# A change to a kernel

A Trainium2 kernel in raw Bass. Each change is traced through the code before it is run; then its result is given, and at the end why.

## The inputs

From the reference program:

~~~python
D_MODEL = 1024
BATCH = 1
SEQ = 1024
DEPTH = 2
DEC_BATCH = 1
DEC_SEQ = 32
PAST_LEN = 512
CHUNK = 64
CONV_W = 4
A_HEADS = 8
A_DK = 128
A_DV = 128
A_QK = A_HEADS * A_DK
A_VW = A_HEADS * A_DV
A_CONV_CH = 2 * A_QK + A_VW
B_HEADS = 16
B_HD = 64
B_W = B_HEADS * B_HD
BAND_CHUNKS = 8
BAND_ROWS = BAND_CHUNKS * CHUNK
MAX_REL = 128
C_HEADS = 8
C_DK = 128
C_DV = 256
C_QK = C_HEADS * C_DK
C_VW = C_HEADS * C_DV
GATE_RANK = 16
GATE_TAU = 16.0
GLA_BLOCK = 16
MEM_LEN = 256
M_HEADS = 4
M_HD = 128
M_W = M_HEADS * M_HD
EPS = 1e-6
L0_SPLITS = (A_CONV_CH, A_HEADS, A_HEADS, A_VW, B_W, B_W, B_W, B_W)
L1_SPLITS = (C_QK, C_QK, C_VW, GATE_RANK, C_VW)
L0_IN = sum(L0_SPLITS)
L1_IN = sum(L1_SPLITS)
kernel_name = 'hybrid_streaming_encoder_step'
~~~

The reference program's inputs, by name, type and shape:

~~~text
x_prompt: float32 [1, 1024, 1024]
x_sample: float32 [1, 32, 1024]
mem_prompt: float32 [1, 256, 1024]
state_l0_gdn_conv: float32 [1, 3, 3072]
state_l0_gdn: float32 [1, 8, 128, 128]
cache_l0_band_k: float32 [1, 512, 16, 64]
cache_l0_band_v: float32 [1, 512, 16, 64]
cache_l0_mem_k: float32 [1, 256, 4, 128]
cache_l0_mem_v: float32 [1, 256, 4, 128]
state_l1_gla: float32 [1, 8, 128, 256]
cache_l1_mem_k: float32 [1, 256, 4, 128]
cache_l1_mem_v: float32 [1, 256, 4, 128]
l0_norm_g: float32 [1024]
l0_w_in: float32 [1024, 8208]
l0_conv_w: float32 [4, 3072]
l0_a_log: float32 [8]
l0_dt_bias: float32 [8]
l0_a_onorm_g: float32 [128]
l0_b_q_g: float32 [64]
l0_b_k_g: float32 [64]
l0_b_rel_bias: float32 [16, 257]
l0_w_out: float32 [2048, 1024]
l0_mnorm_g: float32 [1024]
l0_mem_norm_g: float32 [1024]
l0_w_mkv: float32 [1024, 1024]
l0_mk_g: float32 [128]
l0_w_mq: float32 [1024, 1024]
l0_mq_g: float32 [128]
l0_w_mo: float32 [512, 1024]
l1_norm_g: float32 [1024]
l1_w_in: float32 [1024, 6160]
l1_w_gate_up: float32 [16, 1024]
l1_gate_bias: float32 [1024]
l1_c_onorm_g: float32 [256]
l1_w_out: float32 [2048, 1024]
l1_mnorm_g: float32 [1024]
l1_mem_norm_g: float32 [1024]
l1_w_mkv: float32 [1024, 1024]
l1_mk_g: float32 [128]
l1_w_mq: float32 [1024, 1024]
l1_mq_g: float32 [128]
l1_w_mo: float32 [512, 1024]
~~~

## The kernel

This version passes the check below. Parts that the changes do not touch are left out, as marked.

~~~python
import math
from contextlib import ExitStack
import concourse.bass as bass
from concourse import mybir
F32 = mybir.dt.float32
ACT = mybir.ActivationFunctionType
ALU = mybir.AluOpType
AX = mybir.AxisListType
ds = bass.ds
D = 1024
KD = D // 128
NP, NS = 1024, 32
NTOK = NP + NS
TILES = 9
PAD = TILES * 128
CHUNK = 64
# ... lines 17 to 22 left out
NEG = -1e30
# ... lines 24 to 38 left out
def load_ahead(sp, loads):
    for buf, src, loaded in loads:
        sp.dma_start(buf, src).then_inc(loaded, 16)
# ... lines 42 to 56 left out
def turn_input(nc, ident, ones, eps, x_in, xT, gain, hT, ahead):
    with ExitStack() as ctx:
        def sb(n, shape):
            return ctx.enter_context(nc.sbuf_tensor("turn_" + n, shape, F32))
# ... lines 61 to 76 left out
        with nc.Block() as block:
# ... lines 78 to 108 left out
            def _(act):
                act.dma_start(g[:, :], gain.rearrange("(k p) -> p k", p=128), allow_slow_non_contiguous=True).then_inc(g_ld, 16)
                act.preload_act_table_set("natural_log_exp_and_others")
                def turned(t):
# ... lines 113 to 115 left out
                    act.activation(xT[:, :, cols(t)], TX[:, t % 2, :, 0:rows(t)], ACT.Copy).then_inc(x_act, 1)
                act.wait_ge(consts, 1)
                for t in range(TILES):
# ... lines 119 to 125 left out
                    act.activation(rs[0:r, t:t + 1], rs[0:r, t:t + 1], ACT.Exp, scale=-0.5).then_inc(rs_ok, 1)
# ... lines 127 to 130 left out
            def _(pool):
                pool.memset(ident[:, :], 0.0).then_inc(cleared, 1)
# ... lines 133 to 157 left out
H_A = 8
GC = 384
LEVELS = 6
# ... lines 161 to 165 left out
def gdn(nc, ident, ones, eps, hT, W, w_ld, w_in, conv_w, conv_state, a_log, dt_bias, onorm_g, state_in,
        gate_rows, o_dram, conv_p, conv_s, state_p, state_s, mem, mem_layers, mem_T, xT, xT_dram, OF, S3, ahead):
    with ExitStack() as ctx:
        def sb(name, shape):
            return ctx.enter_context(nc.sbuf_tensor("gdn_" + name, shape, F32))
# ... lines 171 to 175 left out
        causal = sb("causal", [128, 128])
        level = sb("level", [128, LEVELS, 128])
# ... lines 178 to 181 left out
        U = sb("U", [128, 3, 3 + NP + 3 + CHUNK])
        zraw = sb("zraw", [128, NTOK])
        conv = sb("conv", [128, 3, NP + 3 + CHUNK])
        act3 = sb("act3", [128, 3, PAD])
        zs = xT[:, 7, 0:NTOK]
        GB = sb("GB", [128, PAD])
        EG = sb("EG", [128, PAD])
        dec = xT[:, 0, :].rearrange("p (t n) -> p t n", n=128)
# ... lines 190 to 195 stand in the diff
        KR = xT[:, 4, :].rearrange("p (t n) -> p t n", n=128)
        KE = xT[:, 5, :].rearrange("p (t n) -> p t n", n=128)
        KZ = sb("KZ", [128, 2, TILES, 128])
# ... lines 199 to 202 left out
        tap = sb("tap", [128, NP + 3 + CHUNK])
        cwv = sb("cwv", [128, 7])
        Ub = sb("Ub", [128, 2, 128])
        S, Sn = S3[:, 0:2, :], S3[:, 2, :]
# ... lines 207 to 210 left out
        gn = sb("gn", [128, TILES])
        kss, qss, kin, rk, cc, negc, epsq = (sb(n, [128, TILES]) for n in ("kss", "qss", "kin", "rk", "cc", "negc", "epsq"))
# ... lines 213 to 216 left out
        P3 = ctx.enter_context(nc.psum_tensor("gdn_P3", [128, 3, 512], F32))
        X3 = ctx.enter_context(nc.psum_tensor("gdn_X3", [128, 3, 512], F32))
# ... lines 219 to 236 left out
        p_step, tok_done, st_g, x_st, o_padded = sem("p_step"), sem("tok_done"), sem("st_g"), sem("x_st"), sem("o_padded")
# ... lines 238 to 241 left out
        gb_ld = sem("gb_ld")
# ... lines 243 to 248 left out
        next_g, diffs, dec_ok = sem("next_g"), sem("diffs"), sem("dec_ok")
        kk_done, qk_done, at_ok, qk_ok = sem("kk_done"), sem("qk_done"), sem("at_ok"), sem("qk_ok")
        masked, tt_ok, tm_ok = sem("masked"), sem("tt_ok"), sem("tm_ok")
        v_done, v_out, x_done = sem("v_done"), sem("v_out"), sem("x_done")
# ... lines 253 to 263 left out
        FILL_NEXT = {"turn": 8, "k": 4, "q": 4, "qk": 3, "v": 3, "level": 3, "chain": 2, "ws": 2, "su": 1}
        FILL_LAST = {"turn": 4, "k": 4, "q": 4, "qk": 3, "v": 3, "level": 2, "chain": 2, "ws": 2, "su": 0}
        PROJ_ENDS = [8 * (m + 1) for m in range(12)]
        MEM_ENDS = [16 * x + 12 + 4 * m for x in range(4) for m in range(2)]
        def places(fill):
            def steps_at(place, n=0):
# ... lines 270 to 274 left out
                if place == "level":
                    return at + fill["level"] * n
                at += fill["level"] * LAST + fill["chain"]
                return at + (fill["ws"] + fill["su"]) * n
# ... lines 279 to 284 stand in the diff
            return col[:, 3 * g:3 * g + 3].unsqueeze(2).broadcast_to([128, 3, 128])
        def chunk(c):
            t, a = (c // 2, c % 2)
            return t, a, slice(64 * a, 64 * a + 64), slice(64 - 64 * a, 128 - 64 * a)
# ... lines 289 to 294 stand in the diff
                def load_w(n, j, col):
# ... lines 296 to 301 stand in the diff
                    sp.dma_start(state_s[ds(h, 1), :, :].rearrange("o d v -> d (o v)"), Sn[:, :]).then_inc(st_s, 16)
                def store_tails(h):
                    sp.wait_ge(tail_out, h + 1)
                    for j in (1, 2, 0):
                        col = h * 128 + 1024 * j
                        sp.dma_start(conv_p[:, ds(col, 128)], tailsT[3 * j:3 * j + 3, :]).then_inc(st_tail, 16)
                        sp.dma_start(conv_s[:, ds(col, 128)], tailsT[9 + 3 * j:12 + 3 * j, :]).then_inc(st_tail, 16)
                def store_out(h):
                    sp.wait_ge(o_fin, h * 3 + 3)
                    sp.dma_start(o_dram[ds(h * 128, 128), 0:NP], OF[:, 0:NP]).then_inc(st_o, 16)
                    sp.dma_start(o_dram[ds(h * 128, 128), NP:NTOK], OF[:, NP:NTOK]).then_inc(st_o, 16)
# ... lines 313 to 329 left out
                sp.dma_start(alog[:, :], a_log.unsqueeze(1)).then_inc(ld_small, 16)
                sp.dma_start(dtb[:, :], dt_bias.unsqueeze(1)).then_inc(ld_small, 16)
                sp.dma_start(onorm[:, :], onorm_g.unsqueeze(1)).then_inc(ld_small, 16)
# ... lines 333 to 339 left out
                for k in range(KD):
                    sp.dma_start(xT_dram[128 * k:128 * k + 128, :], xT[:, k, 0:NTOK]).then_inc(x_st, 16)
                sp.dma_start(sall[:, :, :], state_in.rearrange("h d v -> d h v")).then_inc(ld_state, 16)
                next_w(0, 0)
                next_w(0, 1)
                sp.wait_ge(d_step, 5)
# ... lines 346 to 351 stand in the diff
                for l in range(2):
                    for m in range(2):
                        sp.dma_start(mem_T[l].rearrange("(k p) t -> p k t", p=128)[:, :, 128 * m:128 * m + 128],
# ... lines 355 to 358 left out
                with sp.Fori(1, H_A - 1) as h:
# ... lines 360 to 401 left out
            def _(pe):
# ... lines 403 to 440 left out
                def head(h, more, before):
# ... lines 442 to 454 left out
                    for g in range(3):
                        for t in range(3):
                            c = 384 * g + 128 * t
                            mm = pe.transpose(X3[:, g, 128 * t:128 * t + 128], act3[:, 1, c:c + 128], ident[:, :])
                        mm.then_inc(k_turn, 1)
                    wait(pe, o_add, h * TILES)
                    for g in range(3):
# ... lines 462 to 470 stand in the diff
                    for g in range(3):
                        pe.wait_ge(k_rows, h * 3 + g + 1)
                        for t in range(3):
                            c = 384 * g + 128 * t
                            mm = pe.transpose(X3[:, g, 128 * t:128 * t + 128], act3[:, 0, c:c + 128], ident[:, :])
                        mm.then_inc(q_turn, 1)
                    fill(FILL["qk"])
                    for g in range(3):
                        pe.wait_ge(q_sq, h * 3 + g + 1)
                        for t in range(3):
                            c = 384 * g + 128 * t
                            mm = pe.matmul(X3[:, g, 128 * t:128 * t + 128], act3[:, 1, c:c + 128], act3[:, 0, c:c + 128],
# ... lines 483 to 486 left out
                    for g in range(3):
                        pe.wait_ge(qk_ok, h * 3 + g + 1)
                        for t in range(3):
                            c = 384 * g + 128 * t
                            mm = pe.transpose(X3[:, g, 128 * t:128 * t + 128], act3[:, 2, c:c + 128], ident[:, :])
                        mm.then_inc(v_turn, 1)
                    pe.wait_ge(tails_ok, h * 2 + 2)
                    pe.transpose(X3[0:18, 2, GC:GC + 128], tails[:, :], ident[:, :]).then_inc(v_turn, 1)
                    for l in range(1, LEVELS):
                        for g in range(3):
# ... lines 497 to 504 stand in the diff
                            pe.wait_ge(v_out, h * 15 + 3 * (l - 1) + g + 1)
                            if l == 1:
                                pe.wait_ge(vb_ok, h * 3 + g + 1)
# ... lines 508 to 515 stand in the diff
                    for g in range(3):
                        pe.wait_ge(tt_ok, h * 18 + 3 * LAST + g + 1)
                        for t in range(3 * g, 3 * g + 3):
                            mm = pe.matmul(P3[:, g, 128 * (t - 3 * g):128 * (t - 3 * g) + 128], KE[:, t, :], TT[:, t, :],
                                           start=True, stop=True)
                        mm.then_inc(w_done, 1)
                        for t in range(3 * g, 3 * g + 3):
                            mm = pe.matmul(X3[:, g, 128 * (t - 3 * g):128 * (t - 3 * g) + 128], TT[:, t, :], VB[:, t, :],
# ... lines 524 to 529 left out
                    for c in range(N):
                        t, a, P, _ = chunk(c)
# ... lines 532 to 548 left out
                        pe.matmul(X3[:, 2, 0:128], KZ[:, a, t, :], Ub[:, t % 2, :], start=True, stop=True).then_inc(su_done, 1)
                        if ends_tile(c):
# ... lines 551 to 554 left out
                            pe.matmul(P3[:, t % 2, 0:128], QK[:, t, :], Ub[:, t % 2, :], start=True, stop=True).then_inc(o_done, 1)
# ... lines 556 to 591 left out
                for q, (row, p0) in enumerate(((G, 0), (beta, 32), (eg, 0), (egl, 0))):
                    for t in range(TILES):
                        c = (q * TILES + t) * H_A
                        bank = pb if p0 else px
                        mm = pe.transpose(bank[:, c:c + H_A], row[:, 128 * t:128 * t + 128], ident[p0:p0 + H_A, p0:p0 + H_A])
                mm.then_inc(tok_done, 1)
                first_tile(8)
# ... lines 599 to 605 stand in the diff
            @block.scalar
            def _(act):
                def proj_copy(n, m):
# ... lines 609 to 613 left out
                    else:
# ... lines 615 to 620 left out
                        if c0 + w > NP:
                            w = NP - c0
                            act.activation(dst[:, 0:w], pj[:, m % 2, 0:w], ACT.Copy)
                            dst = U[:, j, 6 + NP:6 + NTOK]
                            act.activation(dst, pj[:, m % 2, w:w + NS], ACT.Copy).then_inc(proj_out, 1)
                            return
                    act.activation(dst, pj[:, m % 2, 0:w], ACT.Copy).then_inc(proj_out, 1)
                def mem_copy(i):
# ... lines 629 to 632 left out
                        act.wait_ge(tails_ok, H_A * 2)
                    else:
                        act.wait_ge(mk_st[m], 16 * x)
# ... lines 636 to 642 stand in the diff
                    FILL = FILL_NEXT if more else FILL_LAST
                    steps_at = places(FILL)
                    def jobs(steps):
# ... lines 646 to 650 left out
                    def silu_of(j, sem, value):
                        act.wait_ge(sem, value)
                        act.activation(act3[:, j, 0:NP], conv[:, j, 0:NP], ACT.Silu).then_inc(silu, 1)
                        act.activation(act3[:, j, NP:CW], conv[:, j, NP + 3:], ACT.Silu).then_inc(silu, 1)
# ... lines 655 to 676 left out
                    for g in range(3):
                        act.wait_ge(q_turn, h * 3 + g + 1)
                        for t in range(3):
                            s = act.activation(VV[:, 3 * g + t, :], X3[:, g, 128 * t:128 * t + 128], ACT.Square,
                                               accum_out=qss[:, 3 * g + t:3 * g + t + 1])
                        s.then_inc(q_sq, 1)
                    act.preload_act_table_set("natural_log_exp_and_others")
                    wait(act, vb_ok, h * 3)
# ... lines 685 to 691 stand in the diff
                    for l in range(1, LEVELS):
                        for g in range(3):
# ... lines 694 to 700 stand in the diff
                        act.activation(WQ[:, 3 * g:3 * g + 3, 0:4:3, :],
                                       P3[:, g, 0:GC].rearrange("p (t s n) -> p t s n", t=3, s=2), ACT.Copy).then_inc(w_out, 1)
                    jobs(steps_at("chain", 0))
                    act.wait_ge(q_sq, h * 3 + 3)
                    for c in range(N):
                        t, a, P, X = chunk(c)
                        act.wait_ge(ws_done, h * N + c + 1)
                        act.activation(OI[P, t, :], X3[X, c % 2, 0:128], ACT.Copy).then_inc(inter_ok, 1)
                        jobs(steps_at("chain", c + 1) - FILL["su"])
                        if c % 2 == 0 and c:
                            u = t - 1
                            act.wait_ge(o_add, h * TILES + u + 1)
                            act.activation(VV[:, u, :], OI[:, u, :], ACT.Square, accum_out=oss[:, u:u + 1]).then_inc(o_sq, 1)
                        if c in (8, 14):
# ... lines 715 to 718 left out
                            act.activation(rs[:, 3 * g:3 * g + 3], rs[:, 3 * g:3 * g + 3], ACT.Exp, scale=-0.5).then_inc(o_rs, 1)
# ... lines 720 to 728 left out
                    act.activation(rs[:, 6:9], rs[:, 6:9], ACT.Exp, scale=-0.5).then_inc(o_rs, 1)
# ... lines 730 to 734 left out
                act.activation(alog[:, :], alog[:, :], ACT.Exp).then_inc(a_step, 1)
# ... lines 736 to 742 left out
                act.activation(e[:, 0:NTOK], e[:, 0:NTOK], ACT.Exp, scale=-1.0).then_inc(a_step, 1)
# ... lines 744 to 746 left out
                act.activation(b[:, 0:NTOK], ab[32:32 + H_A, 0:NTOK], ACT.Exp, scale=-1.0).then_inc(a_step, 1)
# ... lines 748 to 751 left out
                act.activation(beta[:, 0:NTOK], b[:, 0:NTOK], ACT.Exp, scale=-1.0).then_inc(a_step, 1)
                proj_copy(0, 4)
                act.wait_ge(ld_mem, 64)
                act.wait_ge(x_st, KD * 16)
# ... lines 756 to 761 left out
                act.activation(mss[:, 1, :], mss[:, 1, :], ACT.Exp, scale=-0.5).then_inc(m_rs, 1)
                proj_copy(0, 5)
                act.wait_ge(m_rs, 1)
                for m in range(2):
                    act.activation(M[m], M[m], ACT.Copy, scale=mss[:, 1, m:m + 1]).then_inc(m_scaled, 1)
                proj_copy(0, 6)
                act.wait_ge(d_step, 5)
                act.activation(eg, G, ACT.Exp).then_inc(a_step, 1)
                proj_copy(0, 7)
                act.wait_ge(d_step, 6)
                act.activation(egl, egl, ACT.Exp).then_inc(a_step, 1)
# ... lines 773 to 779 left out
                with act.Fori(1, H_A - 1) as h:
# ... lines 781 to 783 left out
            def _(dve):
                def next_gates(n):
                    wait(dve, diffs, n * TILES)
                    dve.tensor_copy(gn[:, :], tok[:, ds(n, 1), 0, :].rearrange("p o t -> p (o t)")).then_inc(next_g, 1)
# ... lines 788 to 795 stand in the diff
                    dve.wait_ge(o_turn, h * 3 + g + 1)
                    dve.wait_ge(silu_z, h + 1)
                    if g == 0:
                        wait(dve, st_o, h * 32)
                    dve.scalar_tensor_tensor(OF[:, c0:c0 + w], P3[:, 2, 0:w], onorm[:, 0:1], zs[:, c0:c0 + w],
                                             ALU.mult, ALU.mult).then_inc(o_fin, 1)
                def head(h, more, before):
                    wait(dve, params, h * 5)
                    dve.tensor_copy(cwc[:, :, :], taps[:, :, :].rearrange("p (j h) s -> p h j s", j=3)[:, ds(h, 1), :, :]
                                    .rearrange("p o j s -> p (o j) s")).then_inc(params, 1)
                    wait(dve, kz_ok, h * 6)
                    dve.tensor_copy(cur[:, :, :], tok[:, ds(h, 1), 1:3, :].rearrange("p o q t -> p (o q) t")).then_inc(params, 1)
                    for a in range(2):
                        P = slice(64 * a, 64 * a + 64)
                        dve.tensor_copy(cz[P, a, :], tok[P, ds(h, 1), 3, :].rearrange("p o t -> p (o t)")).then_inc(params, 1)
# ... lines 811 to 838 left out
                    dve.tensor_tensor(cc[:, :], cur[:, 0, :], kin[:, :], ALU.mult).then_inc(k_coef, 1)
                    dve.wait_ge(k_coef, h * 4 + 3)
                    wait(dve, masked, h * 18)
                    for g in range(3):
# ... lines 843 to 864 stand in the diff
                        dve.tensor_tensor(g3(VB, g), p3(X3, g), by_token(rk, g), ALU.mult).then_inc(vb_ok, 1)
                    wait(dve, st_tail, h * 96)
                    dve.tensor_copy(tailsT[:, :], X3[0:18, 2, GC:GC + 128]).then_inc(tail_out, 1)
# ... lines 868 to 877 stand in the diff
                    dve.wait_ge(q_eps, h * 2 + 1)
                    dve.tensor_scalar(epsq[:, :], epsq[:, :], EPS * 128.0, None, ALU.mult).then_inc(q_eps, 1)
                    for g in range(3):
                        dve.wait_ge(u0_done, h * 3 + g + 1)
                        dve.tensor_tensor(g3(CU, g), p3(X3, g), by_token(cc, g), ALU.mult).then_inc(cu_ok, 1)
# ... lines 883 to 894 left out
                    for c in range(N):
                        t, a, P, _ = chunk(c)
# ... lines 897 to 914 left out
                        if ends_tile(c):
                            dve.wait_ge(o_done, h * TILES + t + 1)
                            dve.wait_ge(inter_ok, h * N + c + 1)
                            dve.tensor_tensor(OI[:, t, :], OI[:, t, :], P3[:, t % 2, 0:128], ALU.add).then_inc(o_add, 1)
# ... lines 919 to 943 left out
                step(dve.tensor_tensor(egl[:, :].rearrange("p (c n) -> p c n", n=CHUNK), last,
                                       G[:, :].rearrange("p (c n) -> p c n", n=CHUNK), ALU.subtract))
                dve.wait_ge(x_st, KD * 16)
# ... lines 947 to 949 left out
                for m in range(2):
                    for r in range(2):
                        dve.wait_ge(m_turn, 2 * m + r + 1)
                        for l in range(2):
                            dve.tensor_tensor(mT[l][m][:, 4 * r:4 * r + 4, :], X3[:, 2 - r, :].rearrange("p (k n) -> p k n", k=4),
                                              mg[:, l, 4 * r:4 * r + 4].unsqueeze(2).broadcast_to([128, 4, 128]),
                                              ALU.mult).then_inc(m_ok, 1)
                dve.wait_ge(tok_done, 1)
                places_of = tok[:, :, :, :].rearrange("p h q t -> p q t h")
                by_place = [bank[:, 0:4 * TILES * H_A].rearrange("p (q t h) -> p q t h", q=4, t=TILES) for bank in (px, pb)]
# ... lines 960 to 966 stand in the diff
                head(0, True, False)
                with dve.Fori(1, H_A - 1) as h:
# ... lines 969 to 972 left out
            def _(pool):
# ... lines 974 to 977 left out
                pool.memset(fresh[:, :].rearrange("p (c n) -> p c n", n=CHUNK)[:, :, 0:1], 0.0).then_inc(cleared, 1)
                pool.memset(GB[:, CW:PAD], 0.0)
                pool.memset(act3[:, :, CW:PAD], 0.0)
                pool.memset(U[:, :, 0:3], 0.0)
                pool.memset(U[:, :, NP + 6 + NS:], 0.0).then_inc(padded, 1)
                pool.memset(causal[:, :], 0.0).then_inc(p_step, 1)
                pool.memset(level[:, :, :], 0.0).then_inc(p_step, 1)
                pool.wait_ge(p_step, 2)
                pool.affine_select(out=causal[:, :], in_=causal[:, :], compare_op=ALU.is_ge, fill=NEG, base=0,
                                   pattern=[[1, 128]], channel_multiplier=-1).then_inc(p_step, 1)
                for l in range(LEVELS):
# ... lines 989 to 1003 stand in the diff
                def taps_v(n):
                    wait(pool, v_taps, n * 2)
                    wait(pool, conv_v, n * 7)
                    pool.tensor_copy(cwv[:, :], taps[:, 16:24, :][:, ds(n, 1), :].rearrange("p o s -> p (o s)")).then_inc(v_taps, 1)
                    pool.wait_ge(v_taps, n * 2 + 1)
                    pool.tensor_tensor(U[:, 2, NP + 3:NP + 6], cwv[:, 4:7], ones[:, 0:3], ALU.mult).then_inc(v_taps, 1)
                def conv_values(n, steps):
                    w = NP + 3 + CHUNK
                    for i in steps:
# ... lines 1013 to 1019 left out
                        if i == 0 or i % 2:
                            dst = tap if i else conv[:, 2, :]
                            pool.tensor_tensor(dst[:, 0:w], U[:, 2, k:k + w], cwv[:, k:k + 1].broadcast_to([128, w]),
# ... lines 1023 to 1025 left out
                def head(h, more, before):
                    wait(pool, ws_done, h * N)
                    wait(pool, s_ok, h * N)
                    pool.tensor_copy(Ss[:, :], sall[:, ds(h, 1), :].rearrange("p o n -> p (o n)")).then_inc(ss_ok, 1)
                    if before:
                        scale_out(h - 1, 2)
                    pool.wait_ge(params, h * 5 + 4)
# ... lines 1033 to 1043 stand in the diff
                                pool.tensor_tensor(WQ[:, 3 * g:3 * g + 3, 1:3, :].rearrange("p t s n -> p t (s n)"),
# ... lines 1045 to 1062 stand in the diff
                    scale_out(h, 0)
                    if more:
                        conv_values(h + 1, range(3, 7))
                    scale_out(h, 1)
# ... lines 1067 to 1073 stand in the diff
                pool.wait_ge(m_st, 64)
                head(0, True, False)
                with pool.Fori(1, H_A - 1) as h:
# ... lines 1077 to 1082 left out
BAND = 9 * CHUNK
# ... lines 1084 to 1089 left out
def band(nc, ident, ones, eps, hT, W, w_ld, w_in, q_g, k_g, rel_bias, cache_k, cache_v, bias_rows,
# ... lines 1091 to 1093 left out
    with ExitStack() as ctx:
        def sb(n, shape):
            return ctx.enter_context(nc.sbuf_tensor("band_" + n, shape, F32))
# ... lines 1097 to 1130 left out
        for at, w in ((768, 384), (768 + 384 * (H_A - 1), 288)):
# ... lines 1132 to 1146 left out
        eo_ld, x_ld, x_st = [[sem("eo_ld0"), sem("eo_ld0b")], [sem("eo_ld1")], [sem("eo_ld2")]], [sem("x_ld0"), sem("x_ld1")], [sem("x_st0"), sem("x_st1")]
# ... lines 1148 to 1204 left out
        def by_halves(buf, u, at=0):
            w = halves(u)
            return buf[:, at:at + keys(u)].rearrange("p (b n) -> p b n", b=len(w))
        with nc.Block() as block:
            @block.sync
            def _(sp):
                def load_w(n, j):
                    sp.dma_start(W[:, BAND_SLOT[j], :, :], w_cols[:, :, ds(n * 128 + COL[j], 128)]).then_inc(w_ld[j], 16)
                def load_keys(n):
                    sp.dma_start(ckr[:, :, :], cache_k.rearrange("(m p) d -> p m d", p=128)[:, :, ds(n * 128, 128)]).then_inc(ck_ld, 16)
                def load_values(n, p):
                    sp.dma_start(VC[p][:, :, :], cache_v.rearrange("(m p) d -> p m d", p=128)[:, :, ds(n * 128, 128)]).then_inc(vc_ld, 16)
# ... lines 1217 to 1256 left out
                def pair(n, p, more, values):
# ... lines 1258 to 1262 left out
                    sp.dma_start(o_dram[ds(n * 128 + 1024, 128), :], OF[:, :]).then_inc(st_o, 16)
# ... lines 1264 to 1267 left out
                for x, g in enumerate((q_g, k_g)):
                    for e in range(2):
                        sp.dma_start(g2[64 * e:64 * e + 64, x:x + 1], g.unsqueeze(1)).then_inc(g_ld, 16)
# ... lines 1271 to 1295 left out
                sp.wait_ge(x_st[0], 6 * 16)
                sp.wait_ge(x_st[1], 6 * 16)
# ... lines 1298 to 1431 left out
            def _(act):
# ... lines 1433 to 1447 left out
                def take(n, p, m):
# ... lines 1449 to 1451 left out
                    if kind in FAST:
# ... lines 1453 to 1459 left out
                        act.activation(fast_place(target(p, x), UNITS_OF[u], kind), src[:, 0:fast_width(UNITS_OF[u], kind)],
                                       ACT.Copy).then_inc(act_out, 1)
# ... lines 1462 to 1479 left out
                    elif kind == "ko":
                        wait(act, st_k, n * 32)
                        act.activation(KO[0:NS, 4, :], src[0:NS, 0:128], ACT.Copy).then_inc(act_out, 1)
                    elif kind == "ck":
                        wait(act, s_done, (n - 1) * UNITS)
                        act.activation(CK[p][:, :], src, ACT.Copy).then_inc(act_out, 1)
                    else:
# ... lines 1487 to 1490 left out
                        act.activation(VT[p][:, t0:t1, :], src[:, 0:128 * (t1 - t0)].rearrange("p (t n) -> p t n", n=128),
                                       ACT.Copy).then_inc(act_out, 1)
# ... lines 1493 to 1500 left out
                def sigmoid(n, p, step):
# ... lines 1502 to 1508 left out
                    if step == 1:
                        act.activation(s, s, ACT.Exp, scale=-1.0).then_inc(z_act, 1)
                    elif step == 2:
                        act.activation(s, s, ACT.Ln, bias=1.0).then_inc(z_act, 1)
                    else:
                        act.wait_ge(z_log, n + 1)
                        act.activation(s, s, ACT.Exp).then_inc(z_act, 1)
                def pair(n, p, more):
# ... lines 1517 to 1530 left out
                    def copy_turned(u):
# ... lines 1532 to 1537 left out
                        act.activation(ET[:, u % 2, 0:w], PT[:, 0:w], ACT.Copy).then_inc(et_a, 1)
# ... lines 1539 to 1564 left out
            def _(dve):
# ... lines 1566 to 1598 left out
                def normalise(n, p, s, h):
# ... lines 1600 to 1603 left out
                    if s == 4:
                        for e in range(2):
                            P = slice(64 * e, 64 * e + 64)
# ... lines 1607 to 1612 left out
                    else:
                        for e in range(2):
                            P, c0 = slice(64 * e, 64 * e + 64), SPLIT * h + 256 * u
# ... lines 1616 to 1628 left out
                def pair(n, p, more, again=True):
# ... lines 1630 to 1666 left out
                    def gate(u):
# ... lines 1668 to 1676 left out
                        for e in range(2):
                            P = slice(64 * e, 64 * e + 64)
# ... lines 1679 to 1690 left out
                    dve.scalar_tensor_tensor(vraw[:, 0:NTOK], zs[p][:, :], 0.0, vraw[:, 0:NTOK], ALU.min, ALU.subtract).then_inc(z_log, 1)
# ... lines 1692 to 1780 left out
SPLIT = 512
# ... lines 1782 to 1798 left out
        mm = pe.matmul(bank[:, 0:w], left(name, k), right(name, k, unit[0], w),
                       start=name in ("P1", "P5", "P2") and k == 0, stop=k == FAST_K - 1, skip_group_check=True)
# ... lines 1801 to 1814 left out
        elif name in ("P6", "P3", "P7"):
# ... lines 1816 to 1879 left out
def gla(nc, ident, ones, eps, hT, W, w_ld, w_in, w_up, gate_bias, onorm_g, state_in, o_dram, state_p, state_s,
# ... lines 1881 to 1883 left out
    with ExitStack() as ctx:
        def sb(n, shape):
            return ctx.enter_context(nc.sbuf_tensor("gla_" + n, shape, F32))
# ... lines 1887 to 1890 left out
        seen = sb("seen", [128, 128])
# ... lines 1892 to 1910 left out
        AT = sb("AT", [128, TILES, 128])
        CB = AT[:, :, :].rearrange("p t n -> p (t n)")[:, 0:CW]
        KT = sb("KT", [128, TILES, 128])
        S = sb("S", [128, 2, DV_C])
# ... lines 1915 to 1925 left out
        X = ctx.enter_context(nc.psum_tensor("gla_X", [128, 3, 512], F32))
# ... lines 1927 to 1934 left out
        eo_ld, x_ld, x_st = [[sem("eo_ld0"), sem("eo_ld0b")], [sem("eo_ld1")], [sem("eo_ld2")]], [sem("x_ld0"), sem("x_ld1")], [sem("x_st0"), sem("x_st1")]
# ... lines 1936 to 1943 left out
        at_done, at_ok, kt_done, kt_ok = sem("at_done"), sem("at_ok"), sem("kt_done"), sem("kt_ok")
# ... lines 1945 to 1954 left out
        ROUNDS = [(PP, (0, 1)), (X[:, 2, :], (2, 3)), (O[:, 0, :], (4, 5)), (O[:, 1, :], (6, 7)), (PP, (8,))]
# ... lines 1956 to 1991 left out
        with nc.Block() as block:
# ... lines 1993 to 2066 left out
            def _(pe):
# ... lines 2068 to 2098 left out
                def turn_values(h, r):
                    bank, tiles = ROUNDS[r]
# ... lines 2101 to 2220 left out
            def _(act):
# ... lines 2222 to 2231 left out
                def values_out(h, r):
                    bank, tiles = ROUNDS[r]
# ... lines 2234 to 2512 left out
def early_o(sp, o_dram, o_early, o_ld, c, k0=0, k1=8):
# ... lines 2514 to 2557 left out
def finish_layer(nc, l, ident, ones, eps, hT, Wb, late_ld, rest_ld, w_out, w_mq, w_mo, mnorm_g, mq_g, o_dram,
# ... lines 2559 to 2561 left out
    with ExitStack() as ctx:
        def sb(n, shape):
            return ctx.enter_context(nc.sbuf_tensor(f"fin{l}_{n}", shape, F32))
# ... lines 2565 to 2580 left out
        ps = ctx.enter_context(nc.psum_tensor(f"fin{l}_ps", [128, 8, 512], F32))
# ... lines 2582 to 2659 left out
        with nc.Block() as block:
# ... lines 2661 to 2717 left out
            def _(pe):
# ... lines 2719 to 2748 left out
                for b, (n, r) in enumerate(BLOCKS):
# ... lines 2750 to 2760 left out
                    for u, unit_ in enumerate(UNITS_OF):
                        for name in FAST:
# ... lines 2763 to 2768 left out
                            bank = ps[:, step % 2, :]
# ... lines 2770 to 3293 left out
def hybrid_streaming_encoder_step(nc, x_prompt, x_sample, mem_prompt, state_l0_gdn_conv, state_l0_gdn,
# ... lines 3295 to 3306 left out
    gate_rows = scratch("gate_rows", [H_A, PAD])
# ... lines 3308 to 3313 left out
    with ExitStack() as ctx:
        ident = ctx.enter_context(nc.sbuf_tensor("ident", [128, 128], F32))
# ... lines 3316 to 3325 left out
        with nc.sbuf_tensor("o_last", [128, PAD], F32) as o_last, nc.sbuf_tensor("S3", [128, 3, 128], F32) as S3:
            with nc.sbuf_tensor("x_kept", [128, KD, PAD], F32) as x_kept:
# ... lines 3328 to 3365 left out
    outs = [nc.dram_tensor(f"out_{i}_dram", shape, _mybir.dt.from_np(_np.dtype("float32")), kind="ExternalOutput").ap()
            for i, shape in enumerate(_OUTS)]
# ... lines 3368 to 3370 left out
~~~

## The check

Each version is built for the chip and then run in the instruction-level simulator with its race detector on. The run must end, and the outputs must be finite and agree with the reference within bounds. A version can fail by a data race, a semaphore race, a deadlock, NaN or inf, wrong values, a read of memory that it has not written, or a refusal by the build. The simulator fills memory that was never written with NaN and refuses most reads of bytes that still belong to an earlier tile.

## Change 1, to the kernel above

~~~diff
--- before.py
+++ after.py
@@ -190,6 +190,9 @@
         AT = sb("AT", [128, TILES, 128])
         QK = sb("QK", [128, TILES, 128])
         TT = sb("TT", [128, TILES, 128])
+        TI = AT[:, :, CHUNK:128]
+        GO = dec[:, :, CHUNK:128]
+        eyes = sb("eyes", [128, CHUNK])
         TM = xT[:, 1, :].rearrange("p (t n) -> p t n", n=128)
         BT = xT[:, 2, :].rearrange("p (t n) -> p t n", n=128)
         VV = xT[:, 3, :].rearrange("p (t n) -> p t n", n=128)
@@ -279,6 +282,10 @@
             return steps_at
         def g3(buf, g):
             return buf[:, 3 * g:3 * g + 3, :]
+        def own(buf, g):
+            return buf[:, 3 * g:3 * g + 3, 0:CHUNK]
+        def p3_own(bank, g):
+            return bank[:, g, 0:3 * CHUNK].rearrange("p (t n) -> p t n", t=3)
         def p3(bank, g):
             return bank[:, g, 0:GC].rearrange("p (t n) -> p t n", t=3)
         def by_token(col, g):
@@ -289,6 +296,7 @@
         def ends_tile(c):
             return c % 2 == 1 or c == N - 1
         TURN_AT = {10: 0, 16: 1}
+        HALVES = (slice(0, CHUNK), slice(CHUNK, 2 * CHUNK))
         with nc.Block() as block:
             @block.sync
             def _(sp):
@@ -296,6 +304,9 @@
                     sp.dma_start(W[:, j, :, :], w_cols[:, :, ds(col, 128)]).then_inc(w_ld[j], 16)
                 def load_gates(n):
                     sp.dma_start(GB[:, 0:CW], gate_rows[ds(n, 1), 0:CW].to_broadcast([128, CW])).then_inc(gb_ld, 16)
+                    for a, P in enumerate(HALVES):
+                        chunks = gate_rows[ds(n, 1), :].rearrange("o (t a i) -> o t a i", a=2, i=CHUNK)[:, :, a, :]
+                        sp.dma_start(GO[P, :, :], chunks.to_broadcast([CHUNK, TILES, CHUNK])).then_inc(gb_ld, 16)
                 def store_state(h):
                     sp.wait_ge(s_ok, h * N + N)
                     sp.dma_start(state_p[ds(h, 1), :, :].rearrange("o d v -> d (o v)"), S[:, 0, :]).then_inc(st_p, 16)
@@ -346,6 +357,7 @@
                 sp.dma_start(gate_rows, G).then_inc(st_g, 16)
                 sp.wait_ge(st_g, 16)
                 sp.wait_ge(padded, 1)
+                sp.wait_ge(x_st, KD * 16)
                 load_gates(0)
                 next_w(0, 2)
                 sp.wait_ge(m_ok, 8)
@@ -462,9 +474,9 @@
                         if g == 2:
                             wait(pe, o_fin, h * 3)
                         for t in range(3):
-                            c = 384 * g + 128 * t
-                            mm = pe.matmul(P3[:, g, 128 * t:128 * t + 128], act3[:, 1, c:c + 128], act3[:, 1, c:c + 128],
-                                           start=True, stop=True)
+                            for a, P in enumerate(HALVES):
+                                k = act3[:, 1, 384 * g + 128 * t + 64 * a:384 * g + 128 * t + 64 * a + 64]
+                                mm = pe.matmul(P3[P, g, 64 * t:64 * t + 64], k, k, start=True, stop=True)
                         mm.then_inc(kk_done, 1)
                     fill(FILL["q"])
                     pe.wait_ge(silu, h * 6 + 4)
@@ -497,8 +509,9 @@
                             pe.wait_ge(masked, h * 18 + 3 * l + g + 1)
                             pe.wait_ge(tm_ok, h * 15 + 3 * (l - 1) + g + 1)
                             for t in range(3):
-                                mm = pe.matmul(P3[:, g, 128 * t:128 * t + 128], BT[:, 3 * g + t, :], TM[:, 3 * g + t, :],
-                                               start=True, stop=True)
+                                for P in HALVES:
+                                    mm = pe.matmul(P3[P, g, 64 * t:64 * t + 64], BT[P, 3 * g + t, 0:64], TM[P, 3 * g + t, 0:64],
+                                                   start=True, stop=True)
                             mm.then_inc(v_done, 1)
                         fill(1)
                         for g in range(3):
@@ -508,8 +521,9 @@
                                 if g == 2:
                                     pe.wait_ge(tail_out, h + 1)
                             for t in range(3):
-                                mm = pe.matmul(X3[:, g, 128 * t:128 * t + 128], VV[:, 3 * g + t, :], TT[:, 3 * g + t, :],
-                                               start=True, stop=True)
+                                for P in HALVES:
+                                    mm = pe.matmul(X3[P, g, 64 * t:64 * t + 64], VV[P, 3 * g + t, 0:64], TI[P, 3 * g + t, :],
+                                                   start=True, stop=True)
                             mm.then_inc(x_done, 1)
                         fill(FILL["level"] - 1)
                     pe.wait_ge(ke_ok, h * 3 + 3)
@@ -599,7 +613,7 @@
                 pe.wait_ge(padded, 1)
                 pe.wait_ge(o_padded, 1)
                 head(0, True, False)
-                with pe.Fori(1, H_A - 1) as h:
+                for h in range(1, H_A - 1):
                     head(h, True, True)
                 head(H_A - 1, False, True)
                 turn_out(H_A - 1, 2)
@@ -636,7 +650,7 @@
                     act.activation(mem_out[m], pj[:, m, :], ACT.Copy).then_inc(mk_out, 1)
                 def gates(n, g):
                     act.wait_ge(diffs, n * TILES + 3 * g + 3)
-                    act.activation(g3(dec, g), g3(dec, g), ACT.Exp).then_inc(dec_ok, 1)
+                    act.activation(own(dec, g), own(dec, g), ACT.Exp).then_inc(dec_ok, 1)
                 def head(h, more, before):
                     ends = PROJ_ENDS if more else MEM_ENDS
                     left = list(range(len(ends)))
@@ -685,7 +699,7 @@
                     act.activation(rk[:, :], kss[:, :], ACT.Ln, bias=eps[:, 0:1]).then_inc(rk_ok, 1)
                     act.wait_ge(rk_ok, h * 2 + 1)
                     act.activation(rk[:, :], rk[:, :], ACT.Exp, scale=0.5).then_inc(rk_ok, 1)
-                    act.wait_ge(gb_ld, h * 16 + 16)
+                    act.wait_ge(gb_ld, h * 48 + 48)
                     act.activation(EG[:, :], GB[:, :], ACT.Exp).then_inc(eg_ok, 1)
                     jobs(steps_at("v"))
                     act.wait_ge(q_sq, h * 3 + 3)
@@ -694,7 +708,7 @@
                             act.wait_ge(v_done, h * 15 + 3 * (l - 1) + g + 1)
                             if l > 1:
                                 act.wait_ge(x_done, h * 15 + 3 * (l - 2) + g + 1)
-                            act.activation(g3(VV, g), p3(P3, g), ACT.Copy).then_inc(v_out, 1)
+                            act.activation(own(VV, g), p3_own(P3, g), ACT.Copy).then_inc(v_out, 1)
                         jobs(steps_at("level", l))
                     for g in range(3):
                         act.wait_ge(w_done, h * 3 + g + 1)
@@ -788,8 +802,8 @@
                 def difference(n, t):
                     if t == 0:
                         dve.wait_ge(next_g, n + 1)
-                        dve.wait_ge(gb_ld, n * 16 + 16)
-                    dve.scalar_tensor_tensor(dec[:, t, :], GB[:, 128 * t:128 * t + 128], gn[:, t:t + 1], causal[:, :],
+                        dve.wait_ge(gb_ld, n * 48 + 48)
+                    dve.scalar_tensor_tensor(dec[:, t, 0:64], GO[:, t, :], gn[:, t:t + 1], causal[:, 0:64],
                                              ALU.subtract, ALU.add).then_inc(diffs, 1)
                 def finish(h, g):
                     c0, w = 384 * g, 384 if g < 2 else NTOK - 768
@@ -843,22 +857,24 @@
                         dve.wait_ge(kk_done, h * 3 + g + 1)
                         dve.wait_ge(dec_ok, h * 3 + g + 1)
                         for t in range(3 * g, 3 * g + 3):
-                            s = dve.scalar_tensor_tensor(AT[:, t, :], P3[:, g, 128 * (t - 3 * g):128 * (t - 3 * g) + 128],
-                                                         cc[:, t:t + 1], dec[:, t, :], ALU.mult, ALU.mult)
+                            s = dve.scalar_tensor_tensor(AT[:, t, 0:64], P3[:, g, 64 * (t - 3 * g):64 * (t - 3 * g) + 64],
+                                                         cc[:, t:t + 1], dec[:, t, 0:64], ALU.mult, ALU.mult)
                         s.then_inc(at_ok, 1)
                     dve.tensor_scalar(negc[:, :], cc[:, :], -1.0, None, ALU.mult).then_inc(k_coef, 1)
-                    eye = ident[:, :].unsqueeze(1).broadcast_to([128, 3, 128])
+                    eye = eyes[:, :].unsqueeze(1).broadcast_to([128, 3, 64])
                     wait(dve, u0_done, h * 3)
                     wait(dve, o_done, h * TILES)
                     for g in range(3):
                         dve.wait_ge(qk_done, h * 3 + g + 1)
-                        dve.tensor_tensor(g3(QK, g), p3(X3, g), g3(dec, g), ALU.mult).then_inc(qk_ok, 1)
+                        for P in HALVES:
+                            mm = dve.tensor_tensor(g3(QK, g)[P, :, P], p3(X3, g)[P, :, P], own(dec, g)[P, :, :], ALU.mult)
+                        mm.then_inc(qk_ok, 1)
                     for g in range(3):
                         dve.wait_ge(masked, h * 18 + g + 1)
-                        dve.tensor_tensor(g3(TT, g), eye, g3(BT, g), ALU.subtract).then_inc(tt_ok, 1)
+                        dve.tensor_tensor(g3(TI, g), eye, own(BT, g), ALU.subtract).then_inc(tt_ok, 1)
                     for g in range(3):
                         dve.wait_ge(tt_ok, h * 18 + g + 1)
-                        dve.transpose(g3(TM, g), g3(TT, g)).then_inc(tm_ok, 1)
+                        dve.transpose(own(TM, g), g3(TI, g)).then_inc(tm_ok, 1)
                     dve.wait_ge(rk_ok, h * 2 + 2)
                     for g in range(3):
                         dve.wait_ge(v_turn, h * 4 + (g + 1 if g < 2 else 4))
@@ -868,10 +884,14 @@
                     for l in range(1, LEVELS):
                         for g in range(3):
                             dve.wait_ge(x_done, h * 15 + 3 * (l - 1) + g + 1)
-                            dve.tensor_tensor(g3(TT, g), g3(TT, g), p3(X3, g), ALU.subtract).then_inc(tt_ok, 1)
                             if l < LAST:
+                                dve.tensor_tensor(g3(TI, g), g3(TI, g), p3_own(X3, g), ALU.subtract).then_inc(tt_ok, 1)
                                 dve.wait_ge(tt_ok, h * 18 + 3 * l + g + 1)
-                                dve.transpose(g3(TM, g), g3(TT, g)).then_inc(tm_ok, 1)
+                                dve.transpose(own(TM, g), g3(TI, g)).then_inc(tm_ok, 1)
+                            else:
+                                for P in HALVES:
+                                    mm = dve.tensor_tensor(g3(TT, g)[P, :, P], g3(TI, g)[P, :, :], p3_own(X3, g)[P, :, :], ALU.subtract)
+                                mm.then_inc(tt_ok, 1)
                     dve.wait_ge(q_sq, h * 3 + 3)
                     wait(dve, ms_ok, h * 3)
                     dve.tensor_scalar(epsq[:, :], qss[:, :], EPS, None, ALU.add).then_inc(q_eps, 1)
@@ -960,7 +980,9 @@
                 dve.tensor_copy(places_of[:, 0, :, :], by_place[0][:, 0, :, :])
                 dve.tensor_copy(places_of[:, 2:4, :, :], by_place[0][:, 2:4, :, :])
                 step(dve.tensor_copy(places_of[:, 1, :, :], by_place[1][:, 1, :, :]))
-                dve.wait_ge(p_step, 4 + LEVELS)
+                dve.memset(QK[:, :, :], 0.0)
+                dve.memset(TT[:, :, :], 0.0)
+                dve.wait_ge(p_step, 4 + 3 * LEVELS)
                 next_gates(0)
                 for t in range(TILES):
                     difference(0, t)
@@ -989,15 +1011,22 @@
                     v = level[:, l, :].rearrange("p (b u r) -> p b u r", u=2, r=1 << l)[:, :, 1, :]
                     pool.memset(v, 1.0).then_inc(p_step, 1)
                 pool.wait_ge(p_step, 3 + LEVELS)
-                pool.memset(causal[0:CHUNK, CHUNK:128], NEG).then_inc(p_step, 1)
                 for l in range(LEVELS):
                     s, nb = 1 << l, 64 >> l
                     v = level[:, l, :].rearrange("p (b u r) -> p b u r", u=2, r=s)[:, :, 1, :]
                     pool.affine_select(out=v, in_=v, compare_op=ALU.is_ge, fill=0.0, base=0,
                                        pattern=[[-2 * s, nb], [0, s]], channel_multiplier=1).then_inc(p_step, 1)
-                    pool.wait_ge(p_step, 5 + LEVELS + 2 * l)
+                    pool.wait_ge(p_step, 4 + LEVELS + 2 * l)
                     pool.affine_select(out=v, in_=v, compare_op=ALU.is_ge, fill=0.0, base=s - 1,
                                        pattern=[[2 * s, nb], [0, s]], channel_multiplier=-1).then_inc(p_step, 1)
+                pool.wait_ge(p_step, 3 + 3 * LEVELS)
+                pool.tensor_copy(causal[CHUNK:128, 0:CHUNK], causal[CHUNK:128, CHUNK:128]).then_inc(p_step, 1)
+                pool.wait_ge(p_step, 4 + 3 * LEVELS)
+                pool.tensor_copy(level[CHUNK:128, :, 0:CHUNK], level[CHUNK:128, :, CHUNK:128]).then_inc(p_step, 1)
+                for a, P in enumerate(HALVES):
+                    pool.wait_ge(p_step, 5 + 3 * LEVELS + a)
+                    pool.tensor_copy(eyes[P, :], ident[P, P]).then_inc(p_step, 1)
+                pool.wait_ge(p_step, 7 + 3 * LEVELS)
                 def scale_out(h, g):
                     pool.wait_ge(o_rs, h * 3 + g + 1)
                     pool.tensor_tensor(g3(OI, g), g3(OI, g), by_token(rs, g), ALU.mult).then_inc(o_scaled, 1)
@@ -1033,11 +1062,19 @@
                     wait(pool, w_done, h * 3)
                     wait(pool, su_done, h * N)
                     for l in range(LEVELS):
-                        if l == 0:
+                        mask = level[:, l, 0:CHUNK].unsqueeze(1).broadcast_to([128, 3, CHUNK])
+                        for g in range(3):
+                            pool.wait_ge(at_ok, h * 3 + g + 1)
+                            if l == 1:
+                                pool.wait_ge(tt_ok, h * 18 + g + 1)
+                            elif l > 1:
+                                pool.wait_ge(v_done, h * 15 + 3 * (l - 2) + g + 1)
+                            pool.tensor_tensor(own(BT, g), own(AT, g), mask, ALU.mult).then_inc(masked, 1)
+                        if l == 1:
                             for g in range(3):
                                 pool.wait_ge(k_rows, h * 3 + g + 1)
                                 pool.tensor_tensor(g3(KE, g), g3(KR, g), by_token(cur[:, 1, :], g), ALU.mult).then_inc(ke_ok, 1)
-                        elif l == 3:
+                        elif l == 2:
                             pool.wait_ge(eg_ok, h + 1)
                             pool.wait_ge(silu, h * 6 + 4)
                             for g in range(3):
@@ -1045,18 +1082,10 @@
                                                    act3[:, 0, 384 * g:384 * g + 384].rearrange("p (t n) -> p t n", t=3),
                                                    EG[:, 384 * g:384 * g + 384].rearrange("p (t n) -> p t n", t=3),
                                                    ALU.mult).then_inc(qg_ok, 1)
-                        elif l >= 4:
-                            a = l - 4
+                        elif l in (3, 4):
+                            a = l - 3
                             for g in range(3):
                                 pool.tensor_tensor(g3(KZ[:, a, :, :], g), g3(KR, g), by_token(cz[:, a, :], g), ALU.mult).then_inc(kz_ok, 1)
-                        mask = level[:, l, :].unsqueeze(1).broadcast_to([128, 3, 128])
-                        for g in range(3):
-                            pool.wait_ge(at_ok, h * 3 + g + 1)
-                            if l == 1:
-                                pool.wait_ge(tt_ok, h * 18 + g + 1)
-                            elif l > 1:
-                                pool.wait_ge(v_done, h * 15 + 3 * (l - 2) + g + 1)
-                            pool.tensor_tensor(g3(BT, g), g3(AT, g), mask, ALU.mult).then_inc(masked, 1)
                     if more:
                         taps_v(h + 1)
                         conv_values(h + 1, range(3))
@@ -1067,7 +1096,6 @@
                 pool.wait_ge(d_step, 1)
                 taps_v(0)
                 conv_values(0, range(7))
-                pool.wait_ge(p_step, 4 + 3 * LEVELS)
                 pool.wait_ge(ld_state, 16)
                 pool.wait_ge(tok_done, 1)
                 pool.wait_ge(st_g, 16)
~~~

### Trace

1. The diff, hunk by hunk.
- New views `TI = AT[:, :, 64:128]` and `GO = dec[:, :, 64:128]` (dec is `xT[:, 0, :]`); new tile `eyes` [128, 64].
- Helpers `own`, `p3_own`, `HALVES`.
- `load_gates`: two more DMAs from `gate_rows` into `GO`, so `gb_ld` gains 48 per head; `x_st` wait before `load_gates(0)`.
- PE: kk, v and x matmuls become 64×64 halves into `P3[P, g]` and `X3[P, g]`; the PE `Fori` becomes a Python loop.
- ACT: `gates` and the VV copy use `own`; `gb_ld` wait becomes `h*48+48`.
- DVE: `difference` reads `GO` and `causal[:, 0:64]`; AT half width; QK and the final TT get diagonal blocks only; the chain runs in `TI`; memsets of QK and TT; the `p_step` wait becomes `4+3*LEVELS`.
- Pool: NEG memset removed; copies into `causal`, `level`, `eyes`; the mask moves ahead of KE/qg/KZ, which shift to l = 1, 2, 3, 4; the final `p_step` wait is removed.

2. `p_step` count, LEVELS = 6. Two memsets give 2, the causal select 3, six level memsets 9. With the NEG memset gone, the select pairs wait for `4+6+2l` = 10, 12, …, 20, each the count after the first select of pair l. The total is 21 = `3+3*LEVELS`. The causal copy gives 22, the level copy 23, the eyes copies 24 and 25 = `7+3*LEVELS`. Every wait is reachable, and the removed wait for 22 is covered by the wait for 25.

3. Can DVE's wait for 22 be met by the wrong increment? Pool waits for 21 before the causal copy and for 22 before the level copy, so only the causal copy yields 22. It orders `causal[:, 0:64]` before `difference(0, t)`. DVE reads `eyes` after `dve.wait_ge(masked, h*18+g+1)`, and `masked` comes from pool after its wait for 25. Both reads are ordered.

4. `gb_ld`. Three DMAs of 16 each give 48 for head 0, 192 after head 3 and 384 after head 7. Both printed waits ask for the full sum, `n*48+48`. `GO` is `xT[:, 0]` bytes, which the `xT_dram` store reads; `sp.wait_ge(x_st, KD*16)` closes that for head 0. The waits before later `load_gates(n)` calls are left out.

5. Is all of `gate_rows` written? The GO DMA reads the whole row, 9×2×64 = 1152 = PAD, while GB reads only `0:CW`. `sp.dma_start(gate_rows, G)` writes the full [8, PAD] tensor, and PE already transposes `G[:, 128t:128t+128]` for t up to 8. The read is covered by that store, ordered by `sp.wait_ge(st_g, 16)`.

6. The kk matmuls. Both operands are `act3[:, 1, …64]`, 128 partitions, so one row tile. Outputs go to `P3[0:64, g]` and `P3[64:128, g]`: two column tiles on disjoint quadrants. The Trainium skill's "PSUM — Partial Sum Buffer" page states that different column tiles may access one bank at once on disjoint partitions. Each matmul is a single start/stop group, so clearing bits loses no partial sum. Columns reach 64·2+64 = 192, inside the bank.

7. The v and x matmuls. For t = 0: `BT[0:64, 3g, 0:64]` × `TM[0:64, …]` → `P3[0:64, g, 0:64]`, tile (0,0); then `BT[64:128]` × `TM[64:128]` → `P3[64:128, g, 0:64]`, tile (64,64). These are two row tiles writing one bank, back to back with no wait. Does this collide? The same page quotes the vendor that different row tiles cannot access one bank at once and that software must synchronise them; its measured collision is stated for one bank × quadrant. Here row tile 0 always writes quadrants 0–1 and row tile 64 quadrants 2–3, for every t and g. By the quadrant rule they are disjoint; by the stricter bank wording they are not. The kernel itself shows care at bank level: `bank = pb if p0 else px` sends the `p0 = 32` transposes to another bank, though there both write all 128 partitions, the same quadrants. This stays an open risk, not a proven collision.

8. Who writes the narrowed buffers first? `AT[:, t, 0:64]` by DVE, read by pool after `at_ok`. `TI` shares AT's rows but columns 64:128, disjoint bytes. `TI` is written at `eye - own(BT)`, transposed after `tt_ok`, read by x matmuls after `v_out`, which follows `v_done`, `tm_ok` and the `tt_ok` wait. `own(TM)`, `own(BT)`, `own(VV)` are all read only at 0:64.

9. TI across heads. Head h+1's first TI write must follow head h's last readers: the level-5 x matmuls, waited by `x_done` = h*15+13..15, and DVE's final subtract, whose `tt_ok` PE waits on before `w_done` and `u0_done`; `wait(dve, u0_done, h*3)` precedes the new write.

10. The memsets `dve.memset(QK)` and `dve.memset(TT)` carry no increment. Later DVE writes to the diagonal blocks, and PE reads `QK[:, t, :]` and `TT[:, t, :]` whole. Is the memset ordered? The next DVE instruction with an increment is `next_g`, which `difference` waits on, and `diffs`, `tt_ok` follow it. The Trainium skill's PSUM page gives VectorE a strict FIFO queue, so later DVE completions stand behind the memsets, and PE's `tt_ok` and `qk_ok` waits carry that order. The off-diagonal zeros are never rewritten, so heads 1 to 7 keep them.

11. Operand legality. `g3(QK)[P,:,P]` from `p3(X3)[P,:,P]` and `own(dec)[P]`: one PSUM input, same start partition 0 or 64. The final TT subtract likewise. Pool copies touch SBUF only, with source and destination on the same partitions. Six-matmul and two-op groups increment once on the last instruction, so `kk_done`, `v_done`, `x_done`, `qk_ok`, `tt_ok` keep 3, 15, 15, 3, 18 per head.

12. Values. Partition p ≥ 64 needs column j of its own chunk: GO holds half a = 1, causal and level hold the copied 64:128 block, eyes holds `ident[P, P]`. Level l's block size 2s ≤ 64 never crosses chunks, so off-diagonal blocks were zero before. The old upper block was masked by NEG and the lower by the select, matching the zero fill in QK. The 32×32 DVE transpose sees the same diagonal blocks in 64 columns.

13. Pool reorder: can it deadlock? Mask 0 waits `at_ok`, mask 1 waits `tt_ok` h*18+g+1, which needs only mask 0 and `qk_done`. KE at l = 1 is waited by PE only after the level loop. `wait(pool, w_done, h*3)` and `su_done` still stand at the head's start. BT rewrites keep their waits. No cycle appears among the printed lines.

14. Space: `eyes` adds 256 bytes per partition; the total cannot be formed.

15. Weighing. Counts, first writes and values close. The remaining doubts are the row-tile matmuls of step 7, ranked first, then the unsignalled memsets and the unseen waits before later `load_gates` calls, all of the race kind. The riskiest access is `P3[P, g, 64t:64t+64]`; the slice `P` itself keeps the two row tiles on separate quadrants. The forecast is a pass, with a PSUM conflict the main alternative.

Verdict before the run: it passes the check (chance of passing: 57 in 100).

### Result

The version passed the check. It also gave the right result on a Trainium2 chip.

## Why change 1 passed

A near version failed with a data race:

~~~text
RaceCondition: Serialization hazard (Pool instruction with Q7 core 0 reading SBUF partitions 64-79 then Pool instruction with Q7 core 4 reading SBUF partitions 64-79): the earlier instruction is Pool instruction #40 and engine Pool is only synchronized with Pool instructions through #39 when the current instruction issues; two Q7 cores both reading, or both writing, the same 16 SBUF partitions at the same time can corrupt data and hang the Pool engine (seen on trn2 hardware). Make the Pool engine wait for the earlier instruction's completion before it issues the current one.
Earlier instruction:
[cut]
~~~

From that version to this one:

~~~diff
--- before.py
+++ after.py
@@ -1027,4 +1027,5 @@
                     pool.wait_ge(p_step, 5 + 3 * LEVELS + a)
                     pool.tensor_copy(eyes[P, :], ident[P, P]).then_inc(p_step, 1)
+                pool.wait_ge(p_step, 7 + 3 * LEVELS)
                 def scale_out(h, g):
                     pool.wait_ge(o_rs, h * 3 + g + 1)
@@ -1096,5 +1097,4 @@
                 taps_v(0)
                 conv_values(0, range(7))
-                pool.wait_ge(p_step, 7 + 3 * LEVELS)
                 pool.wait_ge(ld_state, 16)
                 pool.wait_ge(tok_done, 1)
~~~

The tightest place is the end of pool's setup. Its last new instruction, `pool.tensor_copy(eyes[P, :], ident[P, P])` with `P` = 64:128, brings `p_step` to 25: 2 memsets, 1 select, 6 memsets, 12 selects, 4 copies. The line after the loop, `pool.wait_ge(p_step, 7 + 3 * LEVELS)`, holds pool until that copy has completed, before `taps_v(0)` issues.

In the near version that wait stood after `conv_values(0, range(7))`. The message has Q7 core 0 and then core 4 reading partitions 64-79, with no wait for the earlier instruction's completion before the later one issues. The pair is cut; likely the earlier instruction is the second `eyes` copy, which starts at partition 64, and the later one is the `cwv` copy in `taps_v(0)` over all 128 partitions. For n = 0 its waits on `v_taps` and `conv_v` ask for 0, and `d_step` counts DVE's steps.

The deciding rule comes from the message: two Q7 cores reading, or writing, the same 16 partitions at once can corrupt data and hang the Pool engine. On trn2 this has been seen to corrupt data and hang the engine, as the message says; the near version was not run on a chip. The Trainium skill's "GPSIMD Engine Reference" says consecutive Pool instructions are no barrier between cores, but warns only of a read after another core's write. The message is stricter.

In the kernel before the change, the last instructions ahead of `taps_v(0)` were `affine_select` calls over all 128 partitions.

The trace in hindsight. Step 2 decided it: the count reaches 25 and the wait for `7+3*LEVELS` was noted, but only as cover for the removed wait for 22 and, in step 3, as what orders the `eyes` copies before `masked`. The trace never saw that it separates the half-partition `eyes` copy from `taps_v(0)`; step 11 passed the pool copies on "source and destination on the same partitions" alone. 

The simulator raised nothing on step 7's row-tile matmuls or step 10's memsets, and the chip result was right; step 10 argued completion from queue order. Steps 4 and 9 rested on left-out lines (later `load_gates` waits, the `u0_done` increment), step 5 on the unprinted shape of `G`.

To carry over. When a change adds GpSimd instructions on a partition range starting at 64, check that a wait or an explicit drain on pool covers each one's completion before a later pool instruction has a different Q7 core read, or write, the same 16 partitions as it does, reads included. Check where that wait stands, not only that its value is reachable.
